# A change to a kernel

A Trainium2 kernel in raw Bass. Each change is traced through the code before it is run; then its result is given, and at the end why.

## The inputs

From the reference program:

~~~python
D_MODEL = 1024
BATCH = 1
SEQ = 256
DEPTH = 2
CHUNK = 64
HEAD_DIM = 64
ATT_HEADS = 8
ATT_KV_HEADS = 2
ATT_GROUP = ATT_HEADS // ATT_KV_HEADS
WINDOW = 128
WIN_CHUNKS = WINDOW // CHUNK
RET_HEADS = 4
RET_QK_DIM = 64
RET_V_DIM = 128
D_ATT = ATT_HEADS * HEAD_DIM
D_KV = ATT_KV_HEADS * HEAD_DIM
D_RQK = RET_HEADS * RET_QK_DIM
D_RET = RET_HEADS * RET_V_DIM
D_MIX = D_ATT + D_RET
D_IN = D_ATT + 2 * D_KV + 2 * D_RQK + 2 * D_RET
SPLIT_POINTS = [D_ATT, D_ATT + D_KV, D_ATT + 2 * D_KV, D_ATT + 2 * D_KV + D_RQK,
                D_ATT + 2 * D_KV + 2 * D_RQK, D_ATT + 2 * D_KV + 2 * D_RQK + D_RET]
N_BUCKETS = 32
MAX_DISTANCE = 128
D_FF = 2816
N_EXPERTS = 8
TOP_K = 2
N_DENSE = (DEPTH + 1) // 2
N_MOE = DEPTH // 2
EPS = 1e-6
NEG = -1e30
kernel_name = "hybrid_swa_sink_retention_moe_block"
f32 = jnp.float32
_drawn_inputs = setup_inputs
def setup_inputs(seed: int = 0) -> dict:
    key = jax.random.key(seed)
    ks = jax.random.split(key, 16)
    nrm = lambda k, shape, scale: jax.random.normal(k, shape, f32) * scale
    return {
        "x": nrm(ks[0], (BATCH, SEQ, D_MODEL), 1.0),
        "ln_mix": 1.0 + nrm(ks[1], (DEPTH, D_MODEL), 0.02),
        "w_in": nrm(ks[2], (DEPTH, D_MODEL, D_IN), D_MODEL ** -0.5),
        "w_out": nrm(ks[3], (DEPTH, D_MIX, D_MODEL), D_MIX ** -0.5),
        "rel_bias_table": nrm(ks[4], (N_BUCKETS, ATT_HEADS), 0.5),
        "sinks": nrm(ks[5], (DEPTH, ATT_HEADS), 1.0),
        "ln_ffn": 1.0 + nrm(ks[6], (DEPTH, D_MODEL), 0.02),
        "ffn_w_gate": nrm(ks[7], (N_DENSE, D_MODEL, D_FF), D_MODEL ** -0.5),
        "ffn_w_up": nrm(ks[8], (N_DENSE, D_MODEL, D_FF), D_MODEL ** -0.5),
        "ffn_w_down": nrm(ks[9], (N_DENSE, D_FF, D_MODEL), D_FF ** -0.5),
        "router_w": nrm(ks[10], (N_MOE, D_MODEL, N_EXPERTS), D_MODEL ** -0.5),
        "exp_w_gate": nrm(ks[11], (N_MOE, N_EXPERTS, D_MODEL, D_FF), D_MODEL ** -0.5),
        "exp_w_up": nrm(ks[12], (N_MOE, N_EXPERTS, D_MODEL, D_FF), D_MODEL ** -0.5),
        "exp_w_down": nrm(ks[13], (N_MOE, N_EXPERTS, D_FF, D_MODEL), D_FF ** -0.5),
        "ln_final": 1.0 + nrm(ks[14], (D_MODEL,), 0.02),
    }
def setup_inputs(seed=0):
    import zlib
    import numpy as np
    out = dict(_drawn_inputs(seed))
    spreads = {}
    factors = {'sinks': 3.158, 'ln_final': 2.878}
    for name, (base, spread) in spreads.items():
        noise = np.random.default_rng([zlib.crc32(name.encode()), seed]).standard_normal(out[name].shape)
        drawn = base * np.exp(spread * noise) if base else spread * noise
        out[name] = __import__('jax').numpy.asarray(drawn.astype(out[name].dtype))
    for name, factor in factors.items():
        out[name] = (out[name] * factor).astype(out[name].dtype)
    return out
~~~

## The kernel

This version passes the check below. Parts that the changes do not touch are left out, as marked.

~~~python
from contextlib import ExitStack
import numpy as np
import concourse.bass as bass
from concourse import mybir
F32 = mybir.dt.float32
F32R = mybir.dt.float32r
I32 = mybir.dt.int32
ALU = mybir.AluOpType
ACT = mybir.ActivationFunctionType
AX = mybir.AxisListType.X
P = 128
SEQ, D_MODEL, DEPTH = 256, 1024, 2
TT = SEQ // P
DK = D_MODEL // P
CHUNK, HEAD_DIM = 64, 64
NCH = SEQ // CHUNK
ATT_HEADS, KV_HEADS = 8, 2
PAIRS = ATT_HEADS // 2
RET_HEADS, RET_V = 4, 128
D_ATT = ATT_HEADS * HEAD_DIM
D_IN = 2304
COL_K, COL_V = 512, 640
COL_RQ, COL_RV, COL_RG = 768, 1280, 1792
N_BUCKETS, MAX_DISTANCE = 32, 128
D_FF = 2816
N_EXPERTS = 8
N_PAIRS = N_EXPERTS // 2
EPS = 1e-6
NEG = -1e30
REL = 192
UNIT = 2048
ALIGN = 128
PIECE = UNIT // 2
RING = 11
HIGHS, LOWS = 6, 3
IN_N = 256
IN_UNITS = D_IN // IN_N
OUT_UNITS = DK // 2
FC = 256
NJ = D_FF // FC
FT = D_FF // P
GU_UNITS = 2 * NJ
DOWN_UNITS = FT // 2
FFN_UNITS = GU_UNITS + DOWN_UNITS
FFN_PIECES = 2 * FFN_UNITS
GU_PIECES = 2 * GU_UNITS
MIX_UNITS = IN_UNITS + OUT_UNITS
MIX_PIECES = 2 * MIX_UNITS
FRONT_UNITS = 2 * MIX_UNITS + FFN_UNITS
FRONT_PIECES = 2 * FRONT_UNITS
IN_PIECES = 2 * IN_UNITS
E_CHUNKS = [(512 * c, 512) for c in range(5)] + [(2560, 256)]
NC = len(E_CHUNKS)
GATE_WHOLE = {7: (0, 1), 23: (2, 3), 35: (4,), 43: (5,)}
UP_WHOLE = {15: (0, 1), 31: (2, 3), 39: (4,), 43: (5,)}
TURNED = {17: 0, 18: 1, 33: 2, 34: 3, 41: 4, 45: 5}
PICK_TURN = 20
WARM = 10
PROB_TURN, RET_TURN, ATT_OUT, RET_OUT, YR_TURN = 12, 13, 14, 17, 20
RET_SCORE = {15: (0, 1), 16: (2, 3)}
EXP_CHUNKS = {7: (0, 1), 8: (2, 3)}
SPREAD_BANKS = (4, 5, 6, 7)
C_ID, C_IOTA, C_TRI, C_ONE, C_DEC = 0, 128, 256, 384, 512
C_COS = C_DEC + RET_HEADS * 256
C_SIN = C_COS + TT * 64
C_RANK = C_SIN + TT * 64
C_ALL = C_RANK + TT * N_EXPERTS
CHOSEN = 1000.0
def constants():
# ... lines 70 to 82 left out
    sign = np.tile([-1.0, 1.0], 32)
# ... lines 84 to 89 left out
def bucket_rows():
    rel = np.arange(REL) - 127
    half = N_BUCKETS // 2
    exact = half // 2
    dist = np.abs(rel)
    ratio = np.log(np.maximum(dist, 1).astype(np.float32) / np.float32(exact)).astype(np.float32)
    large = exact + (ratio / np.float32(np.log(MAX_DISTANCE / exact)) * np.float32(half - exact)).astype(np.int32)
    bucket = np.where(rel > 0, half, 0) + np.where(dist < exact, dist, np.minimum(large, half - 1))
    return (np.arange(N_BUCKETS)[:, None] == bucket[None, :]).astype(np.float32)
class Chain:
    def __init__(self, eng, sem):
        self.eng, self.sem, self.n = eng, sem, 0
    def __call__(self, ins):
        self.n += 1
        ins.then_inc(self.sem, 1)
        self.eng.wait_ge(self.sem, self.n)
    def also(self, ins):
        self.n += 1
        ins.then_inc(self.sem, 1)
def trunk(nc, x, ln_mix, w_in, w_out, rel_bias_table, sinks, ln_ffn, ffn_w_gate, ffn_w_up, ffn_w_down,
          router_w, exp_w_gate, exp_w_up, exp_w_down, ln_final, consts, buckets, out):
    with ExitStack() as ctx:
        def sb(name, shape, dt=F32):
            return ctx.enter_context(nc.sbuf_tensor(name, shape, dt))
        def sem(name):
            return ctx.enter_context(nc.semaphore(name))
# ... lines 116 to 146 left out
        x_sb = sb("x_sb", [P, TT, D_MODEL])
# ... lines 148 to 151 left out
        def at(name, offset, shape, dt=F32):
            return nc.alloc_sbuf_tensor_at(name, shape, dt, offset=base_of + offset)
# ... lines 154 to 174 left out
        hdT_hi = at("hdT_hi", 0, [P, FT, SEQ], F32R)
        hdT_lo = at("hdT_lo", 22528, [P, FT, SEQ], F32R)
# ... lines 177 to 190 left out
        psum = ctx.enter_context(nc.psum_tensor("psum", [P, 8, 512], F32))
        def bank(b):
            return psum[:, b, :]
        def turned(n, k):
            b = ((0, 1, 4, 5) if n == 2 else (0, 1, 2, 3))[k // 2]
            return psum[:, b, (k % 2) * SEQ:(k % 2 + 1) * SEQ]
        def gain_of(n, k):
            col = ((n % 2) * DEPTH + n // 2) * DK + k
            return gain_col[:, col:col + 1]
        def proj_bank(layer, u, t):
            return 4 + (2 * u + t + 2 * layer) % 4
        def gate_chunk(c):
            b, col = (c % 2, 0) if c < 5 else (1, 0)
            return psum[:, b, col:col + E_CHUNKS[c][1]]
        def up_chunk(c):
            b, col = (2 + c % 2, 0) if c < 5 else (1, 256)
            return psum[:, b, col:col + E_CHUNKS[c][1]]
        def expert_products(q):
            if q < 32:
                k, first = q % 8, 2 * (q // 8 % 2)
                return [(first + h, k, slice(512 * h, 512 * (h + 1))) for h in range(2)]
            b = 0 if q < 36 else 2 if q < 40 else 1
            return [(b, 2 * (q % 4) + h, slice(512 * h, 512 * (h + 1))) for h in range(2)]
# ... lines 214 to 218 left out
        skew = nc.dram_tensor("skew", [ATT_HEADS, 64, REL], F32, kind="Internal").ap()
# ... lines 220 to 223 left out
        piece_used = sem("piece_used")
# ... lines 225 to 228 left out
        sinks_landed, product_out = sem("sinks_landed"), sem("product_out")
# ... lines 230 to 247 left out
        x_added = sem("x_added")
# ... lines 249 to 261 left out
        for layer in range(DEPTH):
# ... lines 263 to 267 left out
        def landed_by(kind):
            return 32 if kind == "gu" else 16
# ... lines 270 to 280 left out
        def high_slot(p):
            return w_hi[:, (p - FRONT_PIECES) % HIGHS, :]
        def low_slot(p):
            return w_lo[:, (p - FRONT_PIECES) % LOWS, :]
        def raw_piece(slot, half):
            return raw[:, slot, half * PIECE:(half + 1) * PIECE]
        def high_part(act, p):
            if p >= FRONT_PIECES:
                return
            if p == 0:
                act.wait_ge(first_landed, 16)
            elif p % 2 == 0 or p == 1:
                act.wait_ge(raw_landed[(p // 2) % RING], front_landed[p // 2])
            if p >= HIGHS:
                act.wait_ge(piece_used, p - HIGHS + 1)
            nc.scalar.activation(high_slot(p), raw_piece((p // 2) % RING, p % 2), ACT.Copy).then_inc(hi_made, 1)
        def low_part(eng, p):
            if p >= FRONT_PIECES:
                return
            eng.wait_ge(hi_made, p + 1)
            if p >= LOWS:
                eng.wait_ge(piece_used, p - LOWS + 1)
            eng.tensor_tensor(low_slot(p), raw_piece((p // 2) % RING, p % 2),
                              high_slot(p).bitcast(F32), ALU.subtract).then_inc(lo_vec, 1)
        def high_part_e(act, i, q):
            if q >= FFN_PIECES:
                return
            slot = e_slot[q // 2]
            if q % 2 == 0:
                act.wait_ge(raw_landed[slot], e_total[slot] * i + (front_total[slot] + e_landed[q // 2]))
            act.wait_ge(piece_used, FFN_PIECES * i + (FRONT_PIECES + q - HIGHS + 1))
            nc.scalar.activation(w_hi[:, q % HIGHS, :], raw_piece(slot, q % 2), ACT.Copy).then_inc(hi_made, 1)
        def low_part_e(eng, i, q):
            if q >= FFN_PIECES:
                return
            eng.wait_ge(hi_made, FFN_PIECES * i + (FRONT_PIECES + q + 1))
            eng.wait_ge(piece_used, FFN_PIECES * i + (FRONT_PIECES + q - LOWS + 1))
            eng.tensor_tensor(w_lo[:, q % LOWS, :], raw_piece(e_slot[q // 2], q % 2),
                              w_hi[:, q % HIGHS, :].bitcast(F32), ALU.subtract).then_inc(lo_vec, 1)
        block = ctx.enter_context(nc.Block())
        @block.sync
        def _(sp):
            def load(kind, slot, u, gate, up, down):
                if kind == "gu":
                    j, half = u // 2, u % 2
                    dst = raw[:, slot, :].rearrange("p (k g n) -> p k g n", k=4, g=2)
                    for g, w in enumerate((gate, up)):
                        src = w[half * 4 * P:(half + 1) * 4 * P, j * FC:(j + 1) * FC]
                        sp.dma_start(dst[:, :, g, :], src.rearrange("(k p) n -> p k n", p=P)).then_inc(raw_landed[slot], 16)
                else:
                    dst = raw[:, slot, :].rearrange("p (k n) -> p k n", k=2)
                    src = down[u * 2 * P:(u + 1) * 2 * P, :]
                    sp.dma_start(dst, src.rearrange("(k p) n -> p k n", p=P)).then_inc(raw_landed[slot], 16)
            def load_x(h):
                cols = slice(512 * h, 512 * (h + 1))
                sp.dma_start(x_sb[:, :, cols], x[0, :, cols].rearrange("(t p) d -> p t d", p=P)).then_inc(x_landed[h], 16)
            load_x(0)
            sp.dma_start(gain_rows[0:2 * DK, :], ln_mix.rearrange("l (k d) -> (l k) d", d=P)).then_inc(g_landed, 16)
# ... lines 339 to 407 left out
        def _(pool):
            pool.dma_start(sink_all[:], sinks.rearrange("l h -> (l h)").partition_broadcast(P)).then_inc(sinks_landed, 16)
            def rope(layer, part):
# ... lines 411 to 416 left out
                for t in range(TT):
# ... lines 418 to 426 left out
                    pool.wait_ge(pool_links, 3 * done)
                    pool.tensor_tensor(dst, dst, tmp, ALU.add).then_inc(roped, 1)
                    pool.wait_ge(roped, done)
            first = 0
            for layer in range(DEPTH):
                for s in range(MIX_PIECES):
                    if layer == 0 and s == 3:
                        pool.dma_start(rw_sb[:], router_w[0].rearrange("(k p) e -> p k e", p=P)).then_inc(rw_landed, 16)
                    if s == 5:
                        pool.wait_ge(skew_written, 16)
                        pool.wait_ge(piece_used, first + 1)
                        pool.memset(score[:, 0, :, 0:64], NEG).then_inc(pad_ready, 1)
                    if s == 7:
# ... lines 440 to 450 left out
            pool.wait_ge(gain_landed, 32)
            pool.wait_ge(x_added, n * (4 * N_EXPERTS) + 10)
            pool.tensor_tensor(xg[:, 0, :], x_sb[:, 0, :], gain_last, ALU.mult).then_inc(xg_made, 1)
        @block.scalar
        def _(act):
            high = lambda p: high_part(act, p)
            act.dma_start(cst[:, 0:P], consts[:, 0:P]).then_inc(i_landed, 16)
            act.dma_start(gain_rows[2 * DK:4 * DK, :], ln_ffn.rearrange("l (k d) -> (l k) d", d=P)).then_inc(g_landed, 16)
            act.dma_start(bucket_sb[:], buckets).then_inc(t_landed, 16)
            def norm_squares(n):
                if n == 0:
                    for h in range(2):
                        act.wait_ge(x_landed[h], 16)
                elif n < 4:
                    act.wait_ge(x_added, 4 * n)
                for t in range(TT):
                    nc.scalar.activation(squares[:, t, :], x_sb[:, t, :], ACT.Square,
                                         accum_out=ssum[:, t:t + 1]).then_inc(squared, 1)
            def norm_root(n):
                act.wait_ge(var_made, n + 1)
                nc.scalar.activation(rstd[:, 1, :], rstd[:, 0, :], ACT.Sqrt).then_inc(root_made, 1)
            def turned_high(n, tiles=range(DK)):
                for k in tiles:
                    if k % 2 == 0:
                        act.wait_ge(h_turned, 4 * n + k // 2 + 1)
                    nc.scalar.activation(aT_hi[:, k, :], turned(n, k), ACT.Copy, scale=gain_of(n, k)).then_inc(h_hi, 1)
            act.wait_ge(gain_turned, 1)
            nc.scalar.activation(gain_col[:], psum[:, 7, 2 * REL:2 * REL + 4 * DK], ACT.Copy).then_inc(gain_ready, 1)
            act.wait_ge(gain_ready, 1)
            first = 0
            for layer in range(DEPTH):
                n = 2 * layer
                turned_high(n, range(4))
                if layer == 0:
                    high(0)
                else:
                    high(first - 2 + HIGHS)
                    high(first - 1 + HIGHS)
                turned_high(n, range(4, DK))
                if layer == 0:
                    high(1)
                norm_squares(n)
                if layer == 0:
                    high(2)
                norm_root(n)
                if layer == 0:
                    act.wait_ge(rows_done, 1)
                    for b in range(2):
                        nc.scalar.activation(bias_rows[:, 2 * b:2 * b + 2, :], psum[:, 6 + b, 0:2 * REL].rearrange("p (k r) -> p k r", k=2),
                                             ACT.Copy).then_inc(rows_out, 1)
                    for p in range(3, HIGHS):
                        high(p)
                for s in range(MIX_PIECES):
                    if s < IN_PIECES and s % 2 == 1:
                        u = s // 2
                        act.wait_ge(rstd_made, n + 1)
                        act.wait_ge(piece_used, first + 2 * u + 2)
                        if u == COL_K // IN_N:
                            keys = psum[:, proj_bank(layer, u, 0), 0:128].rearrange("p (h d) -> p h d", h=KV_HEADS)
# ... lines 510 to 535 left out
                    if s == 17:
                        act.wait_ge(piece_used, first + IN_PIECES)
                        act.wait_ge(att_done, layer + 1)
                        for t in range(TT):
                            nc.scalar.activation(aT_hi[:, 0:4, t * P:(t + 1) * P], bank(t).rearrange("p (k t) -> p k t", k=4),
                                                 ACT.Copy).then_inc(ya_hi, 1)
                    if s < MIX_PIECES - 2:
                        high(first + s + HIGHS)
                    if s == RET_OUT:
                        for t in range(TT):
# ... lines 546 to 554 left out
                        nc.scalar.activation(rroot[:], rvar[:], ACT.Sqrt).then_inc(rroot_made, 1)
                    if s == YR_TURN:
                        act.wait_ge(yr_turned, layer + 1)
                        for t in range(TT):
                            nc.scalar.activation(aT_hi[:, 4:8, t * P:(t + 1) * P], bank(t).rearrange("p (k t) -> p k t", k=4),
                                                 ACT.Copy).then_inc(yr_hi, 1)
                first += MIX_PIECES
                if layer == 1:
                    break
                n = 2 * layer + 1
                turned_high(n, range(4))
                high(first - 2 + HIGHS)
                high(first - 1 + HIGHS)
                turned_high(n, range(4, DK))
                norm_squares(n)
                norm_root(n)
                def dense_high(j):
                    act.wait_ge(hid_turned, j + 1)
                    nc.scalar.activation(hdT_hi[:, 2 * j:2 * j + 2, :], bank(4 + j % 2).rearrange("p (k t) -> p k t", k=2),
                                         ACT.Copy).then_inc(hidT_hi, 1)
                for s in range(FFN_PIECES):
                    j = s // 4
                    if s < GU_PIECES and s % 4 == 3:
                        act.wait_ge(rstd_made, n + 1)
                        for t in range(TT):
                            act.wait_ge(piece_used, first + 4 * j + 4)
                            if j >= 1:
                                act.wait_ge(hid_turned, j)
# ... lines 583 to 586 left out
                    if s < FFN_PIECES - 2:
                        high(first + s + HIGHS)
                first += FFN_PIECES
            for k in (0, 1, 4, 5):
# ... lines 591 to 599 left out
            def gather_high(v, b):
                act.wait_ge(gathered, 4 * v + (b + 1))
                nc.scalar.activation(aT_hi[:, 2 * b:2 * b + 2, :], bank(b).rearrange("p (k t) -> p k t", k=2), ACT.Copy).then_inc(g_hi, 1)
            act.wait_ge(route_ready, 1)
            n_pass = act.value_load(passes_i[0:1, 0:1], min_val=1, max_val=2)
            def output_high(o):
                act.wait_ge(piece_used, FFN_PIECES * o + (FRONT_PIECES + FFN_PIECES))
                for b in range(2):
                    nc.scalar.activation(oe_hi[:, 512 * b:512 * (b + 1)], bank(6 + b), ACT.Copy).then_inc(oe_hi_made, 1)
            def act_expert(r, e):
                i, v, j = N_EXPERTS * r + e, N_PAIRS * r + e // 2, e % 2
                for q in range(HIGHS):
                    if e == 0 and q == 2:
                        for b in range(4):
# ... lines 614 to 619 left out
                for q in range(FFN_PIECES):
                    for c in GATE_WHOLE.get(q, ()):
                        act.wait_ge(piece_used, FFN_PIECES * i + (FRONT_PIECES + q + 1))
                        if c == 0:
                            act.wait_ge(rstd_e_made, v + 1)
# ... lines 625 to 636 left out
                    if j == 1 and e < N_EXPERTS - 1 and q in (57, 59):
                        gather_high(v + 1, (q - 57) // 2)
                    high_part_e(act, i, q + HIGHS)
            with act.Fori(0, n_pass) as r:
                nc.scalar.activation(table_first[:], ssum[:, 0:1], ACT.Silu)
# ... lines 642 to 645 left out
            for t in range(TT):
                act.wait_ge(x_added, n_pass * (4 * N_EXPERTS) + (12 + 2 * (t - 1)))
                nc.scalar.activation(squares[:, t, :], x_sb[:, t, :], ACT.Square, accum_out=ssum[:, t:t + 1]).then_inc(squared, 1)
                act.wait_ge(var_made, 5 + t)
                nc.scalar.activation(rstd[:, 1, t:t + 1], rstd[:, 0, t:t + 1], ACT.Sqrt).then_inc(root_made, 1)
# ... lines 651 to 654 left out
        def _(dve):
            link = Chain(dve, vec_links)
            low = lambda p: low_part(dve, p)
            def factor(var, root, scratch, fac):
                link(dve.reciprocal(fac, root))
                link(dve.tensor_tensor(scratch, fac, fac, ALU.mult))
                link(dve.tensor_tensor(scratch, scratch, var, ALU.mult))
                link(dve.tensor_scalar(scratch, scratch, -0.5, 1.5, ALU.mult, ALU.add))
                return dve.tensor_tensor(fac, fac, scratch, ALU.mult)
            def norm_var(n):
                dve.wait_ge(squared, TT * (n + 1))
                dve.tensor_scalar(rstd[:, 0, :], ssum[:], 1.0 / D_MODEL, EPS, ALU.mult, ALU.add).then_inc(var_made, 1)
            def norm_factor(n):
                dve.wait_ge(root_made, n + 1)
                factor(rstd[:, 0, :], rstd[:, 1, :], newton[:, 0, 0:2], rstd[:, 2, :]).then_inc(rstd_made, 1)
                dve.wait_ge(rstd_made, n + 1)
            def turned_low(n, tiles=range(DK)):
                for k in tiles:
                    dve.wait_ge(h_hi, DK * n + (k | 1) + 1)
                    dve.scalar_tensor_tensor(out=aT_lo[:, k, :], in0=turned(n, k), scalar=gain_of(n, k), in1=aT_hi[:, k, :].bitcast(F32),
                                             op0=ALU.mult, op1=ALU.subtract).then_inc(h_lo, 1)
            def add_to_x(n, banks, last):
                for half in range(2):
                    for t in range(TT):
                        if 2 * half + t < 3:
                            dve.wait_ge(product_out, 3 * n + 2 * half + t + 1)
                        else:
                            dve.wait_ge(piece_used, last + 1)
                        xs = x_sb[:, t, 512 * half:512 * (half + 1)]
                        dve.tensor_tensor(xs, bank(banks[2 * t + half]), xs, ALU.add).then_inc(x_added, 1)
            dve.wait_ge(t_landed, 32)
            dve.tensor_copy(table_rows[:], table_sb[:].unsqueeze(2).to_broadcast([N_BUCKETS, ATT_HEADS, 64])).then_inc(rows_ready, 1)
            dve.wait_ge(gain_ready, 1)
            first = 0
            for layer in range(DEPTH):
                n = 2 * layer
                turned_low(n, range(4))
                if layer == 0:
                    low(0)
                else:
                    low(first - 2 + LOWS)
                    low(first - 1 + LOWS)
                turned_low(n, range(4, DK))
                if layer == 0:
                    low(1)
                norm_var(n)
                if layer == 0:
                    low(2)
                norm_factor(n)
                if layer == 0:
                    dve.wait_ge(sinks_landed, 16)
                    for h in range(2):
                        rows = slice(64 * h, 64 * h + 64)
                        src = sink_all[rows, :].rearrange("p (l k h) -> p l k h", l=DEPTH, h=2)[:, :, :, h]
                        link(dve.tensor_copy(sinkc[rows, :, :], src))
                    link(dve.tensor_scalar(nsinkc[:], sinkc[:], -1.0, None, ALU.mult))
                for s in range(MIX_PIECES):
                    if s < IN_PIECES and s % 2 == 1:
                        u = s // 2
                        dve.wait_ge(rstd_made, n + 1)
                        dve.wait_ge(piece_used, first + 2 * u + 2)
                        if u == COL_K // IN_N:
                            keys = psum[:, proj_bank(layer, u, 1), 0:128].rearrange("p (h d) -> p h d", h=KV_HEADS)
# ... lines 718 to 728 left out
                    if s == 7:
                        dve.wait_ge(bias_landed, 32)
                        dve.wait_ge(pad_ready, layer + 1)
                        for c in range(NCH):
                            lo = 64 if c == 0 else 0
                            dve.wait_ge(scored, NCH * layer + c + 1)
                            link(dve.scalar_tensor_tensor(
                                out=score[:, c, :, lo:128], in0=bank(c).rearrange("p (k s) -> p k s", k=PAIRS)[:, :, lo:128],
                                scalar=HEAD_DIM ** -0.5, in1=bias[:, :, lo:128], op0=ALU.mult, op1=ALU.add))
                            cols = slice(c * PAIRS, (c + 1) * PAIRS)
                            link(dve.tensor_reduce(smax[:, cols], score[:, c, :, :], AX, ALU.max))
# ... lines 740 to 743 left out
                        dve.tensor_tensor(esink[:].rearrange("p (c k) -> p c k", c=NCH), sink,
                                          nmax[:].rearrange("p (c k) -> p c k", c=NCH), ALU.add).then_inc(esink_ready, 1)
                    if s == 9:
                        dve.wait_ge(exp_done, 17 * (layer + 1))
# ... lines 748 to 773 left out
                    if s < MIX_PIECES - 2:
                        low(first + s + LOWS)
                    if s == 17:
                        for t in range(TT):
                            dve.wait_ge(r_squared, TT * layer + t + 1)
                            link(dve.tensor_reduce(rsum[:, 4 * t:4 * t + 4], o_sq[:, t, :].rearrange("p (h e) -> p h e", e=RET_V), AX, ALU.add))
                        dve.tensor_scalar(rvar[:], rsum[:], 1.0 / RET_V, EPS, ALU.mult, ALU.add).then_inc(rvar_made, 1)
                        dve.wait_ge(swished, TT * (layer + 1))
                        for t in range(TT):
# ... lines 783 to 786 left out
                        link(factor(rvar[:], rroot[:], newton[:, 1, :], rfac[:]))
                        for t in range(TT):
                            g = proj[:, t, COL_RG:COL_RG + 512].rearrange("p (h e) -> p h e", e=RET_V)
                            r = rfac[:, 4 * t:4 * t + 4].unsqueeze(2).to_broadcast([P, RET_HEADS, RET_V])
                            dve.tensor_tensor(g, g, r, ALU.mult).then_inc(yr_made, 1)
                    if s == YR_TURN:
                        for t in range(TT):
                            dve.wait_ge(yr_hi, TT * layer + t + 1)
                            yr = slice(t * P, (t + 1) * P)
                            dve.tensor_tensor(aT_lo[:, 4:8, yr], bank(t).rearrange("p (k t) -> p k t", k=4),
                                              aT_hi[:, 4:8, yr].bitcast(F32), ALU.subtract).then_inc(yr_lo, 1)
                first += MIX_PIECES
                add_to_x(2 * layer, (4, 5, 6, 7), first - 1)
                if layer == 1:
                    break
                turned_low(2 * layer + 1, range(4))
                low(first - 2 + LOWS)
                low(first - 1 + LOWS)
                turned_low(2 * layer + 1, range(4, DK))
                n = 1
                norm_var(n)
                norm_factor(n)
                for s in range(FFN_PIECES):
                    j = s // 4
                    if s < GU_PIECES and s % 4 == 3:
                        for t in range(TT):
                            dve.wait_ge(gate_made, 2 * j + t + 1)
                            dve.scalar_tensor_tensor(out=hid_d[:, t, :], in0=psum[:, (2 * j + t) % 4, FC:2 * FC], scalar=rstd[:, 2, t:t + 1],
                                                     in1=hid_d[:, t, :], op0=ALU.mult, op1=ALU.mult).then_inc(hid_made, 1)
                    if s % 4 == 1 and 1 <= j <= NJ:
                        dve.wait_ge(hidT_hi, j)
                        cols = slice(2 * (j - 1), 2 * j)
                        dve.tensor_tensor(hdT_lo[:, cols, :], bank(4 + (j - 1) % 2).rearrange("p (k t) -> p k t", k=2),
                                          hdT_hi[:, cols, :].bitcast(F32), ALU.subtract).then_inc(hidT_lo, 1)
                    if s < FFN_PIECES - 2:
                        low(first + s + LOWS)
                first += FFN_PIECES
                add_to_x(1, (6, 7, 2, 3), first - 1)
            for k in (2, 3, 6, 7):
                dve.wait_ge(h_turned, 12 + k // 2 + 1)
                dve.tensor_scalar(rT[:, k, :], turned(3, k), gain_of(3, k), None, ALU.mult).then_inc(rT_vec, 1)
            dve.wait_ge(gain_landed, 16)
            dve.wait_ge(x_added, 12)
            for t in range(TT):
                dve.tensor_tensor(xg[:, t, :], x_sb[:, t, :], gain[:], ALU.mult).then_inc(xg_made, 1)
            link.also(dve.memset(mask3[:, 2 * N_EXPERTS:], 0.0))
            norm_var(3)
            dve.wait_ge(logits_done, 1)
            lg = psum[:, 4, 0:TT * N_EXPERTS].rearrange("p (t e) -> p t e", t=TT)
            order = cst[:, C_RANK:C_RANK + TT * N_EXPERTS].rearrange("p (t e) -> p t e", t=TT)
# ... lines 837 to 839 left out
            def wide(c):
                return c.unsqueeze(2).to_broadcast([P, TT, N_EXPERTS])
            def first_largest(values, top, hot):
                link(dve.tensor_reduce(top, values, AX, ALU.max))
                for t in range(TT):
                    step = link if t == TT - 1 else link.also
                    step(dve.scalar_tensor_tensor(out=tmp[:, t, :], in0=values[:, t, :], scalar=top[:, t:t + 1], in1=order[:, t, :],
                                                  op0=ALU.is_equal, op1=ALU.mult))
                link(dve.tensor_reduce(col, tmp, AX, ALU.max))
                link(dve.tensor_tensor(hot, tmp, wide(col), ALU.is_equal))
            first_largest(lg, top1, hot1)
            link(dve.scalar_tensor_tensor(out=rest, in0=hot1, scalar=-3e38, in1=lg, op0=ALU.mult, op1=ALU.add))
            first_largest(rest, top2, hot2)
            dve.tensor_tensor(mask, hot1, hot2, ALU.add).then_inc(mask_made, 1)
            link.also(dve.tensor_tensor(diff, top2, top1, ALU.subtract))
            norm_factor(3)
# ... lines 856 to 859 left out
            link.also(dve.tensor_reduce(passes_f[:], psum[:, 5, 16:24], AX, ALU.max))
            link(dve.scalar_tensor_tensor(out=posx[:, :, 0:8], in0=mask, scalar=CHOSEN, in1=rank, op0=ALU.mult, op1=ALU.add))
            def mark_slots(i):
                for t in range(TT):
                    for j in range(2):
                        slot = posx[:, t, i + j:i + j + 1] if isinstance(i, int) else posx[:, t, bass.ds(i + j, 1)]
                        dve.tensor_scalar(pick[:, t, j * P:(j + 1) * P], iota, slot, None, ALU.is_equal).then_inc(picked, 1)
            def gather_low(v, b):
                dve.wait_ge(g_hi, 4 * v + (b + 1))
                dve.tensor_tensor(aT_lo[:, 2 * b:2 * b + 2, :], bank(b).rearrange("p (k t) -> p k t", k=2),
                                  aT_hi[:, 2 * b:2 * b + 2, :].bitcast(F32), ALU.subtract).then_inc(g_lo, 1)
            def rstd_low(v):
                dve.wait_ge(rstd_gathered, v + 1)
                dve.tensor_copy(rstd_e[:], psum[:, 5, 300:302]).then_inc(rstd_e_made, 1)
            def output_low(o):
                for b in range(2):
                    dve.wait_ge(oe_hi_made, 2 * o + (b + 1))
                    cols = slice(512 * b, 512 * (b + 1))
                    dve.tensor_tensor(oe_lo[:, cols], bank(6 + b), oe_hi[:, cols].bitcast(F32), ALU.subtract).then_inc(oe_lo_made, 1)
            def add_output(o):
                dve.wait_ge(x_added, 4 * o + 12)
                for t in range(TT):
                    for half in range(2):
                        dve.wait_ge(spread, 4 * o + (2 * t + half + 1))
                        xs = x_sb[:, t, 512 * half:512 * (half + 1)]
                        dve.scalar_tensor_tensor(out=xs, in0=bank(SPREAD_BANKS[2 * t + half]), scalar=gatex[:, t, bass.ds(o, 1)], in1=xs,
                                                 op0=ALU.mult, op1=ALU.add).then_inc(x_added, 1)
            mark_slots(0)
            link(dve.tensor_scalar(passes_f[:], passes_f[:], float(P), 1.0, ALU.is_gt, ALU.add))
# ... lines 889 to 904 left out
            def vec_expert(r, e):
# ... lines 906 to 915 left out
                for q in range(FFN_PIECES):
                    if e > 0 and q == 3:
                        add_output(i - 1)
                    for c in UP_WHOLE.get(q, ()):
                        dve.wait_ge(piece_used, FFN_PIECES * i + (FRONT_PIECES + q + 1))
                        dve.wait_ge(e_gate, NC * i + (c + 1))
                        part = hid_e[:, c % 2, 0:E_CHUNKS[c][1]]
# ... lines 923 to 939 left out
            with dve.Fori(0, n_pass) as r:
# ... lines 941 to 948 left out
                add_output(N_EXPERTS * r + N_EXPERTS - 1)
            dve.wait_ge(x_added, n_pass * (4 * N_EXPERTS) + 12)
            dve.wait_ge(gain_landed, 32)
            for t in range(TT):
                one = slice(t, t + 1)
                dve.wait_ge(squared, 4 * TT + t + 1)
                dve.tensor_scalar(rstd[:, 0, one], ssum[:, one], 1.0 / D_MODEL, EPS, ALU.mult, ALU.add).then_inc(var_made, 1)
                dve.wait_ge(root_made, 5 + t)
                factor(rstd[:, 0, one], rstd[:, 1, one], newton[:, 0, one], rstd[:, 2, one]).then_inc(rstd_made, 1)
# ... lines 958 to 963 left out
        def _(pe):
            def turn(dst, src):
                return pe.matmul(dst, src, ident, is_transpose=True, start=True, stop=True, skip_group_check=True)
            def mm(dst, a, b, start, stop):
                return pe.matmul(dst, a, b, start=start, stop=stop, skip_group_check=True)
            def turn_h(n, halves=range(2)):
                for half in halves:
                    if n == 0:
                        pe.wait_ge(x_landed[half], 16)
                    for t in range(TT):
                        if n > 0:
                            pe.wait_ge(x_added, 4 * (n - 1) + 2 * half + t + 1)
                        for k in range(4 * half, 4 * half + 4):
                            ins = turn(turned(n, k)[:, t * P:(t + 1) * P], x_sb[:, t, k * P:(k + 1) * P])
                            if t == 1 and k % 2 == 1:
                                ins.then_inc(h_turned, 1)
                    if n == 0 and half == 0:
                        pe.wait_ge(g_landed, 32)
                        pe.matmul(psum[:, 7, 2 * REL:2 * REL + 4 * DK], gain_rows[:], ident[0:4 * DK, 0:4 * DK], is_transpose=True,
                                  start=True, stop=True, skip_group_check=True).then_inc(gain_turned, 1)
            def piece(p, products, i=None, tiles=None):
                r = p if i is not None else p - FRONT_PIECES
                high, low = w_hi[:, r % HIGHS, :], w_lo[:, r % LOWS, :]
                if i is None:
                    pe.wait_ge(hi_made, p + 1)
                else:
                    pe.wait_ge(hi_made, FFN_PIECES * i + (FRONT_PIECES + p + 1))
                for n, (dst, hi, lo, cols, start, stop) in enumerate(products):
                    if tiles:
                        pe.wait_ge(h_hi, tiles[n])
                        pe.wait_ge(h_lo, tiles[n])
                    mm(dst, hi, high[:, cols], start, False)
                    mm(dst, lo, high[:, cols], False, False)
                if i is None:
                    pe.wait_ge(lo_vec, p + 1)
                else:
                    pe.wait_ge(lo_vec, FFN_PIECES * i + (FRONT_PIECES + p + 1))
                for n, (dst, hi, lo, cols, start, stop) in enumerate(products):
                    ins = mm(dst, hi, low[:, cols], False, stop)
                ins.then_inc(piece_used, 1)
            def last_two(p, n, hi, lo, banks, ks):
                def products(low, half):
                    for j in range(2):
                        part = (w_lo[:, (p + j - FRONT_PIECES) % LOWS, :] if low else w_hi[:, (p + j - FRONT_PIECES) % HIGHS, :])
                        if half == 0:
                            pe.wait_ge(lo_vec if low else hi_made, p + j + 1)
                        for t in range(TT):
                            toks = slice(t * P, (t + 1) * P)
                            cols = slice(512 * half, 512 * (half + 1))
                            dst = bank(banks[2 * t + half])
                            ins = mm(dst, hi[:, ks[j], toks], part[:, cols], False, low and j == 1)
                            if not low:
                                ins = mm(dst, lo[:, ks[j], toks], part[:, cols], False, False)
                            elif j == 1 and 2 * half + t < 3:
                                ins.then_inc(product_out, 1)
                        if low and half == 1:
                            ins.then_inc(piece_used, 1)
                products(False, 0)
                products(True, 0)
                products(False, 1)
                turn_h(n, (0,))
                products(True, 1)
                turn_h(n, (1,))
            pe.wait_ge(i_landed, 16)
            first = 0
            turn_h(0)
            for layer in range(DEPTH):
                for s in range(MIX_PIECES - 1):
                    if s < IN_PIECES:
                        u, half = s // 2, s % 2
                        if s == 2 and layer == 0:
                            pe.wait_ge(rows_out, 2)
                        if half == 0 and u >= 2:
                            pe.wait_ge(proj_act, IN_UNITS * layer + u - 1)
                            pe.wait_ge(proj_vec, IN_UNITS * layer + u - 1)
                        prods, tiles = [], []
                        for k in range(4):
                            for t in range(TT):
                                kk = 4 * half + k
                                toks = slice(t * P, (t + 1) * P)
                                tiles.append(2 * DK * layer + kk + 1)
                                prods.append((psum[:, proj_bank(layer, u, t), 0:IN_N], aT_hi[:, kk, toks], aT_lo[:, kk, toks],
                                              slice(k * IN_N, (k + 1) * IN_N), kk == 0, kk == DK - 1))
                        piece(first + s, prods, tiles=tiles if u == 0 else None)
                    else:
                        k = s - IN_PIECES
                        if k == 0:
                            pe.wait_ge(ya_hi, TT * (layer + 1))
                            pe.wait_ge(ya_lo, TT * (layer + 1))
                            pe.wait_ge(proj_act, IN_UNITS * (layer + 1))
                            pe.wait_ge(proj_vec, IN_UNITS * (layer + 1))
                        if k == 4:
                            pe.wait_ge(yr_hi, TT * (layer + 1))
                            pe.wait_ge(yr_lo, TT * (layer + 1))
                        if k == DK - 2:
                            last_two(first + s, 2 * layer + 1, aT_hi, aT_lo, (4, 5, 6, 7), (DK - 2, DK - 1))
                            continue
                        prods = []
                        for half in range(2):
                            for t in range(TT):
                                toks = slice(t * P, (t + 1) * P)
                                prods.append((bank(4 + 2 * t + half), aT_hi[:, k, toks], aT_lo[:, k, toks],
                                              slice(512 * half, 512 * (half + 1)), k == 0, k == DK - 1))
                        piece(first + s, prods)
                    if layer == 0 and s == 0:
                        pe.wait_ge(rows_ready, 1)
# ... lines 1070 to 1141 left out
                                ins = mm(dst, s_ret[:, h, t * P:(t + 1) * P], proj[:, 0, v], True, t == 0)
                                if t == 1:
                                    ins = mm(dst, s_ret[:, h, 256:384], proj[:, 1, v], False, True)
                            ins.then_inc(r_out, 1)
                    if s == YR_TURN:
                        pe.wait_ge(yr_made, TT * (layer + 1))
                        for t in range(TT):
                            for k in range(4):
                                ins = turn(psum[:, t, k * P:(k + 1) * P], proj[:, t, COL_RG + k * P:COL_RG + (k + 1) * P])
                        ins.then_inc(yr_turned, 1)
                first += MIX_PIECES
                if layer == 1:
                    break
                for s in range(FFN_PIECES - 1):
                    j = s // 4
                    if s < GU_PIECES:
                        if s % 4 == 0 and j >= 2:
                            pe.wait_ge(hid_made, 2 * (j - 1))
                        prods, tiles = [], []
                        for t in range(TT):
                            for k in range(2):
                                kk = 2 * (s % 4) + k
                                toks = slice(t * P, (t + 1) * P)
                                tiles.append(DK + max(kk + 1, 2 * t + 2))
                                prods.append((bank((2 * j + t) % 4), aT_hi[:, kk, toks], aT_lo[:, kk, toks],
                                              slice(512 * k, 512 * (k + 1)), kk == 0, kk == DK - 1))
                        if s == 4:
                            pe.wait_ge(h_lo, 2 * DK)
                        piece(first + s, prods, tiles=tiles if j == 0 else None)
                    else:
                        ft = s - GU_PIECES
                        if ft == 0:
                            pe.wait_ge(hid_made, 2 * (NJ - 1))
                        if ft % 2 == 0:
                            pe.wait_ge(hidT_hi, ft // 2 + 1)
                            pe.wait_ge(hidT_lo, ft // 2 + 1)
                        if ft == FT - 2:
                            last_two(first + s, 2, hdT_hi, hdT_lo, (6, 7, 2, 3), (FT - 2, FT - 1))
                            continue
                        prods = []
                        for half in range(2):
                            for t in range(TT):
                                toks = slice(t * P, (t + 1) * P)
                                prods.append((bank((6, 7, 2, 3)[2 * t + half]), hdT_hi[:, ft, toks], hdT_lo[:, ft, toks],
                                              slice(512 * half, 512 * (half + 1)), ft == 0, ft == FT - 1))
                        piece(first + s, prods)
                    if s % 4 == 1 and 1 <= j <= NJ:
                        pe.wait_ge(hid_made, 2 * j)
                        if j >= 3:
                            pe.wait_ge(hidT_hi, j - 2)
                            pe.wait_ge(hidT_lo, j - 2)
                        for k in range(2):
                            for t in range(TT):
                                col = k * SEQ + t * P
                                ins = turn(psum[:, 4 + (j - 1) % 2, col:col + P], hid_d[:, t, k * P:(k + 1) * P])
                        ins.then_inc(hid_turned, 1)
# ... lines 1198 to 1230 left out
            def spread_out(o, v):
                pe.wait_ge(rstd_e_made, v + 1)
                for t in range(TT):
                    for half in range(2):
                        if t == 0:
                            pe.wait_ge(oe_hi_made, 2 * o + (half + 1))
                            pe.wait_ge(oe_lo_made, 2 * o + (half + 1))
                        cols = slice(512 * half, 512 * (half + 1))
                        b = SPREAD_BANKS[2 * t + half]
                        mm(bank(b), put[:, t * P:(t + 1) * P], oe_hi[:, cols], True, False)
                        mm(bank(b), put[:, t * P:(t + 1) * P], oe_lo[:, cols], False, True).then_inc(spread, 1)
# ... lines 1242 to 1246 left out
            def tensor_expert(r, e):
                i, v, j = N_EXPERTS * r + e, N_PAIRS * r + e // 2, e % 2
                mine = slice(j * P, (j + 1) * P)
                for q in range(FFN_PIECES):
# ... lines 1251 to 1261 left out
                    else:
# ... lines 1263 to 1265 left out
                        if ft % 4 == 0:
                            pe.wait_ge(e_hi, NC * i + (ft // 4 + 1))
                            pe.wait_ge(e_lo, NC * i + (ft // 4 + 1))
                        prods = []
                        for half in range(2):
# ... lines 1271 to 1275 left out
                    if q in TURNED:
                        c = TURNED[q]
                        pe.wait_ge(e_hid, NC * i + (c + 1))
                        if c == 0:
                            pe.wait_ge(x_added, 4 * i + 12)
                        if c >= 2:
                            pe.wait_ge(e_hi, NC * i + (c - 1))
# ... lines 1283 to 1294 left out
            with pe.Fori(0, n_pass) as r:
                with pe.If(r > 0):
                    pe.wait_ge(x_added, (4 * N_EXPERTS) * r + 12)
                    gather(4 * N_PAIRS * r + 4)
                with pe.Else():
# ... lines 1300 to 1303 left out
_INS = ["x", "ln_mix", "w_in", "w_out", "rel_bias_table", "sinks", "ln_ffn", "ffn_w_gate", "ffn_w_up", "ffn_w_down",
        "router_w", "exp_w_gate", "exp_w_up", "exp_w_down", "ln_final"]
def kernel(**inputs):
    import concourse.bacc as bacc
    from concourse.bass_utils import run_bass_kernel_spmd
    nc = bacc.Bacc("TRN2", target_bir_lowering=False, num_devices=1)
    arrays = {f"in_{name}": np.ascontiguousarray(inputs[name]) for name in _INS}
    arrays["const_tables"] = constants()
    arrays["const_buckets"] = bucket_rows()
    args = [nc.dram_tensor(name, a.shape, mybir.dt.from_np(a.dtype), kind="ExternalInput").ap() for name, a in arrays.items()]
    out = nc.dram_tensor("out", (1, SEQ, D_MODEL), F32, kind="ExternalOutput").ap()
    trunk(nc, *args, out)
    r = run_bass_kernel_spmd(nc, [arrays], core_ids=[0])
    return r.results[0]["out"]
~~~

## The check

Each version is built for the chip and then run in the instruction-level simulator with its race detector on. The run must end, and the outputs must be finite and agree with the reference within bounds. A version can fail by a data race, a semaphore race, a deadlock, NaN or inf, wrong values, a read of memory that it has not written, or a refusal by the build. The simulator fills memory that was never written with NaN and refuses most reads of bytes that still belong to an earlier tile.

## Change 1, to the kernel above

~~~diff
--- before.py
+++ after.py
@@ -485,10 +485,11 @@
                     high(0)
                 else:
                     high(first - 2 + HIGHS)
-                    high(first - 1 + HIGHS)
                 turned_high(n, range(4, DK))
                 if layer == 0:
                     high(1)
+                else:
+                    high(first - 1 + HIGHS)
                 norm_squares(n)
                 if layer == 0:
                     high(2)
@@ -564,8 +565,8 @@
                 n = 2 * layer + 1
                 turned_high(n, range(4))
                 high(first - 2 + HIGHS)
+                turned_high(n, range(4, DK))
                 high(first - 1 + HIGHS)
-                turned_high(n, range(4, DK))
                 norm_squares(n)
                 norm_root(n)
                 def dense_high(j):
@@ -673,15 +674,14 @@
                     dve.wait_ge(h_hi, DK * n + (k | 1) + 1)
                     dve.scalar_tensor_tensor(out=aT_lo[:, k, :], in0=turned(n, k), scalar=gain_of(n, k), in1=aT_hi[:, k, :].bitcast(F32),
                                              op0=ALU.mult, op1=ALU.subtract).then_inc(h_lo, 1)
-            def add_to_x(n, banks, last):
-                for half in range(2):
-                    for t in range(TT):
-                        if 2 * half + t < 3:
-                            dve.wait_ge(product_out, 3 * n + 2 * half + t + 1)
-                        else:
-                            dve.wait_ge(piece_used, last + 1)
-                        xs = x_sb[:, t, 512 * half:512 * (half + 1)]
-                        dve.tensor_tensor(xs, bank(banks[2 * t + half]), xs, ALU.add).then_inc(x_added, 1)
+            def add_to_x(n, banks, last, half):
+                for t in range(TT):
+                    if 2 * half + t < 3:
+                        dve.wait_ge(product_out, 3 * n + 2 * half + t + 1)
+                    else:
+                        dve.wait_ge(piece_used, last + 1)
+                    xs = x_sb[:, t, 512 * half:512 * (half + 1)]
+                    dve.tensor_tensor(xs, bank(banks[2 * t + half]), xs, ALU.add).then_inc(x_added, 1)
             dve.wait_ge(t_landed, 32)
             dve.tensor_copy(table_rows[:], table_sb[:].unsqueeze(2).to_broadcast([N_BUCKETS, ATT_HEADS, 64])).then_inc(rows_ready, 1)
             dve.wait_ge(gain_ready, 1)
@@ -692,11 +692,13 @@
                 if layer == 0:
                     low(0)
                 else:
+                    add_to_x(1, (6, 7, 2, 3), first - 1, 1)
                     low(first - 2 + LOWS)
-                    low(first - 1 + LOWS)
                 turned_low(n, range(4, DK))
                 if layer == 0:
                     low(1)
+                else:
+                    low(first - 1 + LOWS)
                 norm_var(n)
                 if layer == 0:
                     low(2)
@@ -796,13 +798,15 @@
                             dve.tensor_tensor(aT_lo[:, 4:8, yr], bank(t).rearrange("p (k t) -> p k t", k=4),
                                               aT_hi[:, 4:8, yr].bitcast(F32), ALU.subtract).then_inc(yr_lo, 1)
                 first += MIX_PIECES
-                add_to_x(2 * layer, (4, 5, 6, 7), first - 1)
+                add_to_x(2 * layer, (4, 5, 6, 7), first - 1, 0)
                 if layer == 1:
+                    add_to_x(2, (4, 5, 6, 7), first - 1, 1)
                     break
-                turned_low(2 * layer + 1, range(4))
+                turned_low(1, range(4))
+                add_to_x(0, (4, 5, 6, 7), first - 1, 1)
                 low(first - 2 + LOWS)
+                turned_low(1, range(4, DK))
                 low(first - 1 + LOWS)
-                turned_low(2 * layer + 1, range(4, DK))
                 n = 1
                 norm_var(n)
                 norm_factor(n)
@@ -821,7 +825,7 @@
                     if s < FFN_PIECES - 2:
                         low(first + s + LOWS)
                 first += FFN_PIECES
-                add_to_x(1, (6, 7, 2, 3), first - 1)
+                add_to_x(1, (6, 7, 2, 3), first - 1, 0)
             for k in (2, 3, 6, 7):
                 dve.wait_ge(h_turned, 12 + k // 2 + 1)
                 dve.tensor_scalar(rT[:, k, :], turned(3, k), gain_of(3, k), None, ALU.mult).then_inc(rT_vec, 1)
@@ -1023,10 +1027,9 @@
                 products(False, 1)
                 turn_h(n, (0,))
                 products(True, 1)
-                turn_h(n, (1,))
             pe.wait_ge(i_landed, 16)
             first = 0
-            turn_h(0)
+            turn_h(0, (0,))
             for layer in range(DEPTH):
                 for s in range(MIX_PIECES - 1):
                     if s < IN_PIECES:
@@ -1045,6 +1048,8 @@
                                 prods.append((psum[:, proj_bank(layer, u, t), 0:IN_N], aT_hi[:, kk, toks], aT_lo[:, kk, toks],
                                               slice(k * IN_N, (k + 1) * IN_N), kk == 0, kk == DK - 1))
                         piece(first + s, prods, tiles=tiles if u == 0 else None)
+                        if s == 0:
+                            turn_h(2 * layer, (1,))
                     else:
                         k = s - IN_PIECES
                         if k == 0:
@@ -1151,6 +1156,7 @@
                         ins.then_inc(yr_turned, 1)
                 first += MIX_PIECES
                 if layer == 1:
+                    turn_h(3, (1,))
                     break
                 for s in range(FFN_PIECES - 1):
                     j = s // 4
@@ -1168,6 +1174,8 @@
                         if s == 4:
                             pe.wait_ge(h_lo, 2 * DK)
                         piece(first + s, prods, tiles=tiles if j == 0 else None)
+                        if s == 0:
+                            turn_h(1, (1,))
                     else:
                         ft = s - GU_PIECES
                         if ft == 0:
~~~

### Trace

1. The diff, in order.
 - Act, layer head: `high(first - 1 + HIGHS)` moves behind `turned_high(n, range(4, DK))`. It touches w_hi, raw, hi_made and piece_used.
 - Act, FFN head: the same swap for n = 1.
 - DVE: `add_to_x` takes `half` and adds one half per call. It touches x_sb, banks 2 to 7, product_out, piece_used and x_added.
 - DVE, layer 1 head: `add_to_x(1, (6, 7, 2, 3), first - 1, 1)` now stands after `turned_low(2, range(4))`, and the second low moves behind the last four tiles.
 - DVE, end of mix: half 0 is added, then for layer 1 half 1. For layer 0 come turned_low of four tiles, half 1, low, four tiles, low.
 - DVE, end of FFN: half 0 only.
 - PE: `turn_h(n, (1,))` leaves `last_two`, and the first turn covers half 0 only.
 - PE: `turn_h(2 * layer, (1,))` follows piece s = 0 of the mix, `turn_h(3, (1,))` follows layer 1's mix loop, and `turn_h(1, (1,))` follows FFN piece s = 0. These touch h_turned and x_added.

2. Start, n = 0. Does piece(0) need anything that now comes after it?
 - PE turns half 0 into banks 0 and 1 (`(0, 1, 2, 3)[k // 2]`), and h_turned reaches 2.
 - Act makes aT_hi tiles 0 to 3, then `high(0)`. DVE makes tiles 0 to 3, then `low(0)`. Both precede the second group of tiles.
 - piece(0) waits for h_hi and h_lo up to 4, hi_made 1 and lo_vec 1. All are reachable. It writes proj_bank(0,0,t) = 4 and 5.
 - turn_h(0,(1,)) then waits `x_landed[1]`, fills banks 2 and 3, and brings h_turned to 4. Act's `4 * n + k // 2 + 1` of 3 and 4 is met.
 - The gain transpose still follows half 0 and uses bank 7. No cycle forms.

3. Layer 0 end of mix, n = 1.
 - `last_two` issues turn_h(1,(0,)), waiting for x_added 1 and 2. DVE's half 0 add gives these after product_out 1 and 2.
 - h_turned then reaches 6, Act raises h_hi to 12, and DVE raises h_lo to 12.
 - DVE's half 1 add waits for product_out 3 and piece_used `last+1`. Both come from products(True,1), which PE issues without waiting for that add.
 - FFN piece s = 0 has tiles `DK + max(kk + 1, 2 * t + 2)`, which are 10 and 12. It writes banks 0 and 1, whose turned tiles are consumed by h_lo 10 and 12.
 - DVE's half 1 add may still be reading banks 5 and 7 then. These banks differ from 0 and 1, so there is no overlap.

4. Weights around the same point.
 - The mix loop's last `high(first + s + HIGHS)` and `low(first + s + LOWS)`, at s = MIX_PIECES - 3, make high through new first+3 and low through new first.
 - piece(first) therefore needs hi_made first+1 and lo_vec first+1, both made before the moved lines.
 - `high(first - 1 + HIGHS)` waits for piece_used first, which last_two supplies. `low(first - 1 + LOWS)` also waits for piece_used first.
 - piece(first+1) needs low first+1, which DVE issues before its second tile group. The order of the slots is unchanged.

5. turn_h(1,(1,)) waits for x_added 3 and 4, then writes banks 2 and 3.
 - Group j = 1 uses banks 2 and 3 only after `pe.wait_ge(h_lo, 2 * DK)`, which is 16.
 - aT tiles 6 and 7 are overwritten only after h_turned 8, and so after products(True,1) has read them. The Trainium skill's TensorE page states that MATMULs start and complete in program order.
 - norm_squares(1) waits for x_added 4, so the squares see both halves.

6. Layer 0 end of FFN, n = 2. The banks are `(6, 7, 2, 3)`, taken as `banks[2 * t + half]`: half 0 is in 6 (t = 0) and 2 (t = 1), and half 1 is in 7 (t = 0) and 3 (t = 1).
 - PE last_two: turn_h(2,(0,)) waits for x_added 5 and 6 and writes banks 0 and 1. Then products(True,1) finishes banks 7 and 3.
 - DVE: add half 0 reads 6 and 2 (x_added 5, 6). Next is `turned_low(2, range(4))`, giving h_lo 17, 18, 19, 20. Only after it does the half 1 add read bank 7, then bank 3.

7. What does PE do next in layer 1? At s = 0, u = 0, half = 0 the target is proj_bank(1,0,t) = 4 + (0 + t + 2) % 4, which is bank 6 for t = 0 and bank 7 for t = 1. Is the write to bank 7 held until the half 1 add has read it?
 - `if half == 0 and u >= 2` is false, so there is no projection wait.
 - `piece` waits for hi_made first+1, which the FFN loop's highs supply.
 - The tiles are `2 * DK * layer + kk + 1` = 17 for kk = 0. The second product (t = 1, kk = 0) waits only for h_hi 17 and h_lo 17, then issues `mm(..., start=True)` on bank 7, columns 0 to 255.
 - DVE's read of bank 7 stands three or more instructions after the one raising h_lo to 17. Even h_lo 20 does not cover it.
 - lo_vec is waited only after the high products have been issued, and low(first) was made in the FFN loop, so it carries no order either.
 - The next x_added wait on PE is in `turn_h(2 * layer, (1,))` (7 and 8), after piece(first) as a whole.

8. Did the old order cover this? Yes. The full add preceded turned_low(2), and turn_h(2,(1,)) in last_two waited for x_added 7 and 8 before layer 1's first piece. The move removed both covers. PE can write bank 7 before or while DVE reads the FFN sum there. The sum for token tile 0, columns 512 to 767, would be replaced by a partial projection, and a simultaneous access is also the bank × quadrant collision that the PSUM page of the Trainium skill describes.

9. Does bank 6 have the same fault? Its half 0 read raised x_added to 5, and turn_h(2,(0,)) waited for 5 and 6. That is ordered. Bank 3 is next written later in the layer, behind turn_h's x_added 8. Half 1 turns for n = 2 go to banks 4 and 5, disjoint from 6 and 7.

10. n = 3. DVE adds half 0 then half 1 (x_added 9 to 12). turn_h(3,(0,)) waits for 9 and 10, and turn_h(3,(1,)) waits for 11 and 12 and writes banks 2 and 3, while the products sit in 4 to 7. The rT lines wait for h_turned 12 + k // 2 + 1, up to 16, which both halves supply. Some of the Act router lines are left out, and nothing rests on them.

11. Weighing. No cycle of waits appears, so the run can reach layer 1. There the PE write of bank 7 in piece s = 0 and DVE's half 1 read of bank 7 have no ordering edge on any schedule, and the likely timing puts the write first. Wrong sums would follow, but the race detector should meet the unordered pair first. The forecast is a data race on PSUM bank 7.

Verdict before the run: it fails with a data race (chance of passing: 4 in 100).

### Result

The version failed with a data race.

~~~text
PsumBankConflict: PSUM bank conflict (core 0): DVE READ(psum) and the earlier PE WRITE(psum) both use PSUM bank 7, partitions 0-31, and nothing orders them: the earlier instruction is PE instruction #1541 and engine DVE is only synchronized with PE instructions through #1536.
Prior Instruction I-10889 :  PE Matmult out=[dt.float32@psum_set+3584:[[4096, 128], [1, 256]]] in=[dt.float32r@w_hi_set+4096:[[6144, 128], [1, 256]], dt.float32r@aT_lo_set+128:[[2048, 128], [1, 128]]] start_tensor_calc=False stop_tensor_calc=False tile_size=(128, 128) tile_position=(0, 0) 
Current Instruction I-5072 : DVE TensorTensor wait:S[product_out]>=6 out=[dt.float32@x_sb_set+512:[[2048, 128], [1, 512]]] in=[dt.float32@psum_set+3584:[[4096, 128], [1, 512]], dt.float32@x_sb_set+512:[[2048, 128], [1, 512]]] op=AluOpType.add  update:S[x_added]++1
~~~

## Trying a fix

Steps 7 and 8 found this fault. PE's matmul into bank 7, columns 0 to 255, meets the DVE add waiting for `product_out` 6. That add raises `x_added` to 7, so PE must wait for 7 before layer 1's first piece; moving the add back would undo the change.

~~~diff
--- before.py
+++ after.py
@@ -1035,4 +1035,6 @@
                     if s < IN_PIECES:
                         u, half = s // 2, s % 2
+                        if s == 0 and layer == 1:
+                            pe.wait_ge(x_added, 7)
                         if s == 2 and layer == 0:
                             pe.wait_ge(rows_out, 2)
~~~

The wait puts every layer 1 write to bank 7 behind DVE's read. The risk is a cycle, but the add needs only the four half 0 tiles and products that `last_two` has already issued, and none of them needs the new piece. Bank 3 stays covered by the wait for 8 in `turn_h`. Banks 4 and 5 are rewritten only after piece s = 1 has waited for tile 24. Left-out lines are the remaining doubt, so a pass is likely. Chance of passing: 91 in 100.

The patched version passed the check.

The run confirms that the wait orders the pair and that no cycle of waits results; it does not show what a chip does, since the patched version was not run on one. This cures the fault. It gives up a little overlap: the bank 6 products of layer 1's first piece need only `x_added` 6 but now also wait for 7. DVE's add on bank 3 may still overlap the piece. The printed code shows no other place to mend.

## Why change 1 failed

The deciding rule comes from the PSUM page of the Trainium skill, and the message agrees: two engines that use one bank × quadrant need an ordering between them. Before the change, the place of the whole add ahead of `turned_low` and the half 1 turn inside `last_two` supplied it. A chip would be harmed: the FFN sum can be overwritten before it is read, or the accesses can collide (not run).

The trace in hindsight. The forecast was right. Step 7 decided it, with step 8 naming the two lost covers. The result confirms that no deadlock stopped the run before layer 1. The `start=True` matmul that step 7 names is followed on the same bank by the aT_lo partner that the message names. The patched version settles for the checker the doubts closed in steps 2 to 5 and 10, whose lines it keeps. Step 10 set the left-out Act router lines aside without resting on them.

To carry over. When a PSUM read is moved later past the increment that lets PE go on, map each bank by half and token tile and check that PE's next write to that bank, with `start=True` or without, waits for the read's own increment or for one ordered after it, not only for an earlier increment on the reader's queue.
